# A change to a kernel

A Trainium2 kernel in raw Bass. Each change is traced through the code before it is run; then its result is given, and at the end why.

## The inputs

From the reference program:

~~~python
D_MODEL = 1024
BATCH = 1
SEQ = 512
DEPTH = 2
DEC_BATCH = 8
DEC_SEQ = 1
PAST_LEN = 1024
PAGE_SIZE = 128
N_HEADS = 8
N_KV = 2
HEAD_DIM = 64
GROUP = N_HEADS // N_KV
WINDOW = 128
BLOCK = WINDOW
GLA_HEADS = 4
GLA_DK = 64
GLA_DV = 128
GATE_RANK = 16
GATE_TAU = 16.0
CHUNK = 16
D_FF = 2816
N_EXPERTS = 8
TOP_K = 2
D_FF_EXPERT = 1408
N_DENSE = (DEPTH + 1) // 2
N_MOE = DEPTH // 2
EPS = 1e-6
Q_W = N_HEADS * HEAD_DIM
KV_W = N_KV * HEAD_DIM
GK_W = GLA_HEADS * GLA_DK
GV_W = GLA_HEADS * GLA_DV
PROJ_W = Q_W + 2 * KV_W + 2 * GK_W + 2 * GV_W + GATE_RANK + 2 * D_MODEL
kernel_name = 'hybrid_swa_gla_adaln_decode_step'
_drawn_inputs = setup_inputs
def setup_inputs(seed: int = 0) -> dict:
    key = jax.random.key(seed)
    ks = jax.random.split(key, 32)
    f32 = jnp.float32
    def nrm(k, shape, scale):
        return jax.random.normal(k, shape, f32) * scale
    cw = min(WINDOW, PAST_LEN)
    D = D_MODEL
    return {
        'x_prompt': nrm(ks[0], (BATCH, SEQ, D), 1.0),
        'x_sample': nrm(ks[1], (DEC_BATCH, DEC_SEQ, D), 1.0),
        'cache_k': nrm(ks[2], (DEPTH, DEC_BATCH, cw, N_KV, HEAD_DIM), 1.0),
        'cache_v': nrm(ks[3], (DEPTH, DEC_BATCH, cw, N_KV, HEAD_DIM), 1.0),
        'state_gla': nrm(ks[4], (DEPTH, DEC_BATCH, GLA_HEADS, GLA_DK, GLA_DV), 4.0),
        'c_prompt': nrm(ks[5], (BATCH, D), 1.0),
        'c_sample': nrm(ks[6], (DEC_BATCH, D), 1.0),
        'ada_w': nrm(ks[7], (DEPTH, D, 6 * D), 0.5 * D ** -0.5),
        'ada_b': nrm(ks[8], (DEPTH, 6 * D), 0.02),
        'norm1_g': 1.0 + nrm(ks[9], (DEPTH, D), 0.05),
        'norm2_g': 1.0 + nrm(ks[10], (DEPTH, D), 0.05),
        'w_in': nrm(ks[11], (DEPTH, D, PROJ_W), D ** -0.5),
        'q_norm_g': 1.0 + nrm(ks[12], (DEPTH, HEAD_DIM), 0.05),
        'k_norm_g': 1.0 + nrm(ks[13], (DEPTH, HEAD_DIM), 0.05),
        'attn_sinks': nrm(ks[14], (DEPTH, N_HEADS), 1.0),
        'gla_wa2': nrm(ks[15], (DEPTH, GATE_RANK, GK_W), GATE_RANK ** -0.5),
        'gla_ba': nrm(ks[16], (DEPTH, GK_W), 0.1),
        'gla_norm_g': 1.0 + nrm(ks[17], (DEPTH, GLA_DV), 0.05),
        'w_branch_a': nrm(ks[18], (DEPTH, Q_W, D), Q_W ** -0.5),
        'w_branch_b': nrm(ks[19], (DEPTH, GV_W, D), GV_W ** -0.5),
        'w_out': nrm(ks[20], (DEPTH, D, D), D ** -0.5),
        'ffn_w_gate': nrm(ks[21], (N_DENSE, D, D_FF), D ** -0.5),
        'ffn_w_up': nrm(ks[22], (N_DENSE, D, D_FF), D ** -0.5),
        'ffn_w_down': nrm(ks[23], (N_DENSE, D_FF, D), D_FF ** -0.5),
        'router_w': nrm(ks[24], (N_MOE, D, N_EXPERTS), D ** -0.5),
        'router_b': nrm(ks[25], (N_MOE, N_EXPERTS), 0.01),
        'moe_w_gate': nrm(ks[26], (N_MOE, N_EXPERTS, D, D_FF_EXPERT), D ** -0.5),
        'moe_w_up': nrm(ks[27], (N_MOE, N_EXPERTS, D, D_FF_EXPERT), D ** -0.5),
        'moe_w_down': nrm(ks[28], (N_MOE, N_EXPERTS, D_FF_EXPERT, D), D_FF_EXPERT ** -0.5),
    }
def setup_inputs(seed=0):
    import zlib
    import numpy as np
    out = dict(_drawn_inputs(seed))
    spreads = {}
    factors = {'q_norm_g': 8.0, 'attn_sinks': 20.65, 'gla_norm_g': 4.816, 'router_b': 5.544}
    for name, (base, spread) in spreads.items():
        noise = np.random.default_rng([zlib.crc32(name.encode()), seed]).standard_normal(out[name].shape)
        drawn = base * np.exp(spread * noise) if base else spread * noise
        out[name] = __import__('jax').numpy.asarray(drawn.astype(out[name].dtype))
    for name, factor in factors.items():
        out[name] = (out[name] * factor).astype(out[name].dtype)
    return out
~~~

## The kernel

This version passes the check below. Parts that the changes do not touch are left out, as marked.

~~~python
from contextlib import ExitStack
import numpy as np
import concourse.bass as bass
# ... lines 4 to 9 stand in the diff
P = 128
D = 1024
KT = D // P
T = 512
NS = 8
N = T + NS
HN = N // 2
L = 2
NB = T // P
# ... lines 19 to 22 left out
E = 8
FE = 11
SUB = 32
NI = P // SUB
EPS = 1e-6
SLOTS = 3
PAIRS = 3
ADA = 6 * KT
W1 = 15
# ... lines 32 to 42 stand in the diff
S_GN = S_QK + L * 2
S_SINK = S_GN + L
S_SINKC = S_SINK + L * NH
# ... lines 46 to 48 left out
def build(nc, xT, cT, wst, cst, sml, wa2, kcT, vc, st, yT, kp, vp, sp_, ks, vs, ss):
    ctx = ExitStack()
    with ctx:
        sems = {}
        def sem(name):
            if name not in sems:
                sems[name] = ctx.enter_context(nc.semaphore(name))
            return sems[name]
        pos = [(nc.sbuf_base + 31) // 32 * 32]
        def at(name, shape, dt, offset):
            return nc.alloc_sbuf_tensor_at(name, shape, dt, offset=offset)
        def fixed(name, shape, dt=F32):
            t = at(name, shape, dt, pos[0])
            n = 4 * int(np.prod(shape[1:]))
# ... lines 63 to 68 stand in the diff
        wh = fixed("wh", [P, SLOTS, 1024], F32R)
        wl = fixed("wl", [P, SLOTS, 1024], F32R)
        B0 = pos[0]
        Bh = fixed("Bh", [P, 8, N], F32R)
        Bl = fixed("Bl", [P, 8, N], F32R)
        Z0 = pos[0]
# ... lines 75 to 77 left out
        cs = fixed("cs", [P, C_END])
# ... lines 79 to 92 left out
        rt = at("rt", [P, N], F32, Z0 + 16640)
        ri = at("ri", [P, N], F32, Z0 + 18720)
        tn = at("tn", [P, KT, N], F32, G0)
        hf = at("hf", [P, KT, N], F32, G0 + 16640)
        hidh = at("hidh", [P, FE, N], F32R, Z0)
# ... lines 98 to 109 stand in the diff
        PT = at("PT", [P, 4, 512], F32, G0 + 8192)
        vtok = at("vtok", [P, NB, P], F32, G0 + 16384)
# ... lines 112 to 144 left out
        S = at("S", [P, NB, 2, 2, GV], F32, B0 + 16640 + 8320)
        ta = at("ta", [P, 2, N], F32, Z0 + 27040)
        mf = at("mf", [P, KT, N], F32, Z0 + 10400)
        ident = cs[:, C_ID:C_ID + P]
        ones = cs[:, C_ONE:C_ONE + P]
        blk = cs[:, C_BLK:C_BLK + P]
        U16 = cs[:, C_U:C_U + P]
        MSK = cs[:, C_M:C_M + P]
# ... lines 153 to 158 stand in the diff
        def two(ap):
            return ap.rearrange("p (a b) -> p a b", a=2)
        base = {}
        jobs = {}
        njobs = {}
        s = L * ADA
        j = 0
# ... lines 166 to 173 stand in the diff
                s += ns_
                j += nj
        assert s == TOTAL
        def slot(s0, k, i=0):
            return (s0 + k) % SLOTS, (s0 + k) // SLOTS + i
        def r_use(s0, k, i=0):
            return (s0 - L * ADA + k) // SLOTS + i
        def psj(j0, k, i=0):
            return (j0 + k) % PAIRS, (j0 + k) // PAIRS + i
        def products_read(eng, name, l):
            end = jobs[name, l] + njobs[name, l]
            for p in range(PAIRS):
                if (end - p + 2) // PAIRS:
                    eng.wait_ge(acc_free[p], (end - p + 2) // PAIRS)
        raw_full = [sem(f"raw_full{i}") for i in range(SLOTS)]
        ada_used = [sem(f"ada_used{i}") for i in range(SLOTS)]
        hi_made = [sem(f"hi_made{i}") for i in range(SLOTS)]
        split_made = [sem(f"split_made{i}") for i in range(SLOTS)]
# ... lines 192 to 204 stand in the diff
        @block.sync
        def _(sp):
            def slab(idx, j):
                sp.dma_start(raw[:, j, :], wst[idx, :, :]).then_inc(raw_full[j], 16)
            for j in range(SLOTS):
                slab(j, j)
            with sp.Fori(1, L * ADA // SLOTS) as i:
                for j in range(SLOTS):
                    sp.wait_ge(ada_used[j], i)
                    slab(i * SLOTS + j, j)
            n0 = L * ADA // SLOTS
# ... lines 216 to 231 stand in the diff
            pool.dma_start(c_in[:], cT).then_inc(sem("c_landed"), 16)
            pool.dma_start(sm[:], sml).then_inc(sem("small_in"), 16)
            pool.dma_start(cs[:], cst).then_inc(sem("const_in"), 16)
            pool.dma_start(wa[:], wa2).then_inc(sem("wa_in"), 16)
            outs = 0
            for l in range(L):
                pool.wait_ge(sem("Hh_made"), upto("Hh_made", l, KT))
                pool.wait_ge(sem("H_made"), upto("H_made", l, KT))
# ... lines 240 to 253 left out
                pool.dma_start(ss[l], Sst[:]).then_inc(sem("cache_out"), 16)
                pool.wait_ge(sem("S_made"), upto("S_made", l, NB))
# ... lines 256 to 262 stand in the diff
                pool.wait_ge(sem("S_out"), upto("S_out", l, 32))
            pool.wait_ge(sem("y_out"), 16)
        @block.tensor
        def _(pe):
            def blocks(todo):
                for sl, b, xh, xl, p, first, last, s_first, s_last in todo:
                    w_h, w_l = wh[:, sl, b * P:b * P + P], wl[:, sl, b * P:b * P + P]
                    for h in range(2):
                        out = ps[:, 2 * p + h, 0:HN]
                        cols = slice(h * HN, h * HN + HN)
# ... lines 273 to 278 left out
            def slab_ready(s0, k, i):
                sl, _ = slot(s0, k)
                pe.wait_ge(split_made[sl], r_use(s0, k, i) + 1)
                return sl, split_used[(sl - 1) % SLOTS]
            def free_pair(j0, k, i=0):
                p, u = psj(j0, k, i)
                if not (isinstance(u, int) and u == 0):
                    pe.wait_ge(acc_free[p], u)
                return p
            def product8(s0, j0, k, i, xh, xl):
                sl, before = slab_ready(s0, k, i)
# ... lines 290 to 292 left out
            def products8(name, l, n, xh, xl):
                s0, j0 = base[name, l], jobs[name, l]
# ... lines 295 to 300 left out
                for k in range(n // 3 * 3, n):
                    product8(s0, j0, k, 0, xh, xl)
            def plain(out_pair, lhsT, rhs, first, last):
                for h in range(2):
# ... lines 305 to 310 stand in the diff
                    for j in range(SLOTS):
                        pe.wait_ge(raw_full[j], 16 * i + 16 * (l * ADA // SLOTS + 1))
# ... lines 313 to 317 left out
            for l in range(L):
                def norm_sum(name, which):
                    j0 = jobs[name, l]
# ... lines 321 to 326 left out
                pe.wait_ge(sem("H_made"), upto("H_made", l, KT))
# ... lines 328 to 453 left out
                for n in range(NB):
                    for h in range(GH):
                        q, r = h // 2, h % 2
                        for i in range(NI):
                            rows = SUB * (i + 1)
# ... lines 459 to 484 left out
                s0, j0 = base["br", l], jobs["br", l]
                for mp in range(4):
                    for br in range(2):
                        sl, before = slab_ready(s0, 2 * mp + br, 0)
                        for m in range(2):
                            p = free_pair(j0, 4 * mp + 2 * br + m)
                            blocks([(sl, 4 * m + k, Bh[:, 4 * br + k, :], Bl[:, 4 * br + k, :], p, k == 0, k == 3,
                                     before if m == 0 and k == 0 else None, acc_full[p]) for k in range(4)])
# ... lines 493 to 517 stand in the diff
                        sl, before = slab_ready(s0, k, e * FE)
                        p, u = psj(j0, k)
                        pe.wait_ge(acc_free[p], u + e * 10)
                        blocks([(sl, b, Hh[:, b, :], Hl[:, b, :], p, b == 0, b == KT - 1,
                                 before if b == 0 else None, acc_full[p]) for b in range(KT)])
                    pe.wait_ge(sem("hid_made"), upto("hid_made", l, (e + 1) * FE))
                    for m in range(KT):
                        p, u = psj(j0, 2 * FE + m)
                        pe.wait_ge(acc_free[p], u + e * 10)
                        for k in range(FE):
                            bi = m * FE + k
                            if bi % KT == 0:
                                sl, before = slab_ready(s0, 2 * FE + bi // KT, e * FE)
# ... lines 531 to 533 left out
        def _(act):
            steps = [0]
            def link(inst):
                steps[0] += 1
                inst.then_inc(sem("act_step"), 1)
                act.wait_ge(sem("act_step"), steps[0])
            def split_high(s0, k, i=0):
                sl, u = slot(s0, k + LEAD, i)
                r = r_use(s0, k + LEAD, i)
                act.wait_ge(raw_full[sl], 16 * (u + 1))
                if sl == SLOTS - 1:
                    act.wait_ge(split_used[sl], r + 1)
                elif not (isinstance(r, int) and r == 0):
                    act.wait_ge(split_used[sl], r)
                act.activation(wh[:, sl, :], raw[:, sl, :], ACT.Copy).then_inc(hi_made[sl], 1)
            def take(j0, k, i=0):
# ... lines 550 to 555 stand in the diff
            act.wait_ge(sem("x_in"), 16)
            for l in range(L):
                ne = 2 if l == 0 else E
                def norm(name, which):
# ... lines 560 to 568 left out
                    act.activation(two(rt[:]), pair(p), ACT.Sqrt, bias=eps[:], scale=1.0 / D).then_inc(acc_free[p], 1)
                    if name == "n1" and l == 0:
                        act.wait_ge(sem("mod_made"), 2 * L)
                    for k in range(KT):
                        act.wait_ge(sem("tn_made"), upto("tn_made", l, which * KT + k + 1))
                        act.activation(hf[:, k, 0:T], tn[:, k, 0:T], ACT.Identity, bias=mod[:, l, (3 * which) * KT + k, 0:1],
# ... lines 575 to 580 stand in the diff
                if l == 0:
                    for k in range(LEAD):
                        split_high(first, k - LEAD)
                s0, j0 = base["w1", l], jobs["w1", l]
# ... lines 585 to 670 left out
                s0, j0 = base["w3", l], jobs["w3", l]
# ... lines 672 to 693 left out
                for k in range(8):
                    split_high(base["br", l], k)
                    if k % 2:
                        for m in (k - 1, k):
                            act.wait_ge(sem("mf_made"), upto("mf_made", l, m + 1))
                            act.activation(Hh[:, m, :], mf[:, m, :], ACT.Copy).then_inc(sem("Mh_made"), 1)
                for k in range(8):
                    split_high(base["wo", l], k)
# ... lines 702 to 712 stand in the diff
                        p, u = psj(j0, 2 * m)
                        act.wait_ge(acc_full[p], u + e * 10 + 1)
                        act.activation(two(sg[:, m % 2, :]), pair(p), ACT.Silu).then_inc(acc_free[p], 1)
                        split_high(s0, 2 * m + 1, e * FE)
                        p, u = psj(j0, 2 * m + 1)
                        act.wait_ge(acc_free[p], u + e * 10 + 1)
                        act.activation(hidh[:, m, :], hm[:, m % 3, :], ACT.Copy).then_inc(sem("hidh_made"), 1)
# ... lines 720 to 722 left out
        def _(dve):
            steps = [0]
            def link(inst):
                steps[0] += 1
                inst.then_inc(sem("dve_step"), 1)
                dve.wait_ge(sem("dve_step"), steps[0])
            def split_low(s0, k, i=0):
                sl, _ = slot(s0, k + LEAD, i)
# ... lines 731 to 733 left out
            def take(j0, k, i=0):
                p, u = psj(j0, k, i)
                dve.wait_ge(acc_full[p], u + 1)
                return p
            def bc(ap, n, axis=2):
                v = ap.unsqueeze(axis)
                return v.broadcast_to([n if i == axis else k for i, k in enumerate(v.shape)])
# ... lines 741 to 743 left out
            for l in range(L):
# ... lines 745 to 747 left out
                for w in range(2):
                    sc1 = mod[:, l, (3 * w + 1) * KT:(3 * w + 2) * KT, :]
                    dve.scalar_tensor_tensor(out=sc1, in0=sc1, scalar=1.0,
                                             in1=bc(sm[:, S_N + (2 * l + w) * KT:S_N + (2 * l + w + 1) * KT], 9),
                                             op0=ALU.add, op1=ALU.mult).then_inc(sem("mod_made"), 1)
            def add_residual(l, p, m, which, n_tmp):
                gi = (2 + 3 * which) * KT + m
                dve.scalar_tensor_tensor(out=x[:, m, 0:HN], in0=ps[:, 2 * p, 0:HN], scalar=mod[:, l, gi, 0:1],
                                         in1=x[:, m, 0:HN], op0=ALU.mult, op1=ALU.add)
                dve.scalar_tensor_tensor(out=x[:, m, HN:T], in0=ps[:, 2 * p + 1, 0:T - HN], scalar=mod[:, l, gi, 0:1],
                                         in1=x[:, m, HN:T], op0=ALU.mult, op1=ALU.add)
                dve.tensor_tensor(xs_tmp[:, m % 2, :], ps[:, 2 * p + 1, T - HN:HN], mod[:, l, gi, 1:9], ALU.mult
# ... lines 760 to 765 stand in the diff
            dve.wait_ge(sem("qg8_made"), 1)
            for l in range(L):
                ne = 2 if l == 0 else E
                def norm(name, which):
                    p, u = psj(jobs[name, l], 0)
                    dve.wait_ge(acc_free[p], u + 1)
                    link(dve.reciprocal(ri[:], rt[:]))
                    for k in range(KT):
                        dve.tensor_tensor(tn[:, k, :], x[:, k, :], ri[:], ALU.mult).then_inc(sem("tn_made"), 1)
                    dve.wait_ge(sem("tn_made"), upto("tn_made", l, (which + 1) * KT))
# ... lines 776 to 781 stand in the diff
                                          ).then_inc(sem("H_made"), 1)
                norm("n1", 0)
# ... lines 784 to 935 left out
                s0, j0 = base["br", l], jobs["br", l]
                for mp in range(4):
# ... lines 938 to 952 left out
                    for m in range(2):
                        dve.wait_ge(sem("Mh_made"), upto("Mh_made", l, 2 * mp + m + 1))
                        dve.tensor_tensor(Hl[:, 2 * mp + m, :], mf[:, 2 * mp + m, :], Hh[:, 2 * mp + m, :].bitcast(F32),
                                          ALU.subtract).then_inc(sem("M_made"), 1)
                s0, j0 = base["wo", l], jobs["wo", l]
                for k in range(KT):
# ... lines 959 to 964 stand in the diff
                    dve.wait_ge(sem("rl_done"), upto("rl_done", l, 1))
                    rb = sm[:, S_RB:S_RB + E]
# ... lines 967 to 971 left out
                    def choose(logits, best, chosen, tmp, i):
# ... lines 973 to 975 left out
                        link(dve.tensor_reduce(col(i + 1), tmp[:], AX, ALU.max))
                        link(dve.tensor_tensor(chosen[:], tmp[:], bc(col(i + 1), E), ALU.is_equal))
# ... lines 978 to 983 stand in the diff
                    link(dve.reciprocal(col(7), col(6)))
# ... lines 985 to 1009 stand in the diff
                        dve.tensor_tensor(two(hm[:, m % 3, :]), two(sg[:, m % 2, :]), pair(p), ALU.mult
                                          ).then_inc(acc_free[p], 1)
                        dve.wait_ge(sem("hidh_made"), upto("hidh_made", l, e * FE + m + 1))
                        dve.tensor_tensor(hidl[:, m, :], hm[:, m % 3, :], hidh[:, m, :].bitcast(F32), ALU.subtract
                                          ).then_inc(sem("hid_made"), 1)
# ... lines 1015 to 1021 left out
def slabs(inputs):
# ... lines 1023 to 1028 left out
    for l in range(L):
# ... lines 1030 to 1046 left out
            ex = [(inputs["ffn_w_gate"][0][:, e * hw:e * hw + hw], inputs["ffn_w_up"][0][:, e * hw:e * hw + hw],
                   inputs["ffn_w_down"][0][e * hw:e * hw + hw]) for e in range(2)]
        else:
            ex = [(inputs["moe_w_gate"][0, e], inputs["moe_w_up"][0, e], inputs["moe_w_down"][0, e]) for e in range(E)]
        for wg, wu, wd in ex:
# ... lines 1052 to 1059 stand in the diff
    c[:, C_ID:C_ID + P] = np.eye(P)
    c[:, C_ONE:C_ONE + P] = 1.0
# ... lines 1062 to 1064 left out
    slope = 2.0 ** -(np.arange(1, NH + 1, dtype=np.float64))
    dist = P + i[:, None] - np.arange(2 * P)[None]
    ok = (dist >= 0) & (dist <= P)
# ... lines 1068 to 1073 stand in the diff
    from concourse.bass_utils import run_bass_kernel_spmd as run
    v = {k: np.asarray(a) for k, a in inputs.items()}
# ... lines 1076 to 1115 left out
~~~

## The check

Each version is built for the chip and then run in the instruction-level simulator with its race detector on. The run must end, and the outputs must be finite and agree with the reference within bounds. A version can fail by a data race, a semaphore race, a deadlock, NaN or inf, wrong values, a read of memory that it has not written, or a refusal by the build. The simulator fills memory that was never written with NaN and refuses most reads of bytes that still belong to an earlier tile.

## Change 1, to the kernel above

~~~diff
--- before.py
+++ after.py
@@ -4,6 +4,7 @@
 from concourse import mybir
 F32 = mybir.dt.float32
 F32R = mybir.dt.float32r
+I32 = mybir.dt.int32
 ACT = mybir.ActivationFunctionType
 ALU = mybir.AluOpType
 AX = mybir.AxisListType.X
@@ -32,11 +33,15 @@
 W3 = 20
 Z_GA, Z_Q, Z_K, Z_V, Z_GQ, Z_GK, Z_GV = 0, 1, 5, 6, 7, 9, 11
 EXP_SLABS = 3 * FE
+CAP = 224
+CT = CAP // 2
+ITEM_JOBS = 1 + FE + 2 + KT + KT
+RING = 11
 LAYER_SLABS = [W1 + W3 + 8 + 8 + 2 * EXP_SLABS, W1 + W3 + 8 + 8 + E * EXP_SLABS]
 TOTAL = L * ADA + sum(LAYER_SLABS)
 LEAD = 2
-C_ID, C_ONE, C_BLK, C_U, C_M, C_BIAS, C_BS, C_RANK = 0, 128, 256, 384, 512, 640, 2688, 2824
-C_END = C_RANK + 8
+C_ID, C_ONE, C_BLK, C_U, C_M, C_BIAS, C_BS, C_RANK, C_SLOT = 0, 128, 256, 384, 512, 640, 2688, 2824, 2832
+C_END = C_SLOT + CAP
 S_ADAB = 0
 S_N = S_ADAB + L * ADA
 S_QK = S_N + L * 2 * KT
@@ -63,6 +68,7 @@
             pos[0] += (n + 31) // 32 * 32
             return t
         x = fixed("x", [P, KT, N])
+        H0 = pos[0]
         Hh = fixed("Hh", [P, KT, N], F32R)
         Hl = fixed("Hl", [P, KT, N], F32R)
         raw = fixed("raw", [P, SLOTS, 1024])
@@ -98,12 +104,26 @@
         hidl = at("hidl", [P, FE, N], F32R, Z0 + 22880)
         sg = at("sg", [P, 2, N], F32, Z0 + 45760)
         hm = at("hm", [P, 3, N], F32, Z0 + 49920)
-        gbc = at("gbc", [P, E, N], F32, B0)
-        GT = at("GT", [E, N], F32, B0 + 16640)
-        GTm = at("GTm", [E, E, N], F32, Z0)
-        lg = at("lg", [P, 5, E], F32, Z0 + 20800)
-        rr = [at(f"rr{i}", [P, 5, E], F32, Z0 + 21000 + 160 * i + 88) for i in range(8)]
-        r1 = [at(f"r1{i}", [P, 5, 1], F32, Z0 + 22624 + 32 * i) for i in range(10)]
+        XE = at("XE", [P, 2, KT, CAP], F32R, H0)
+        ST = at("ST", [P, 2, N], F32R, H0 + 14336)
+        Sel = at("Sel", [P, NB + 1, CAP], F32R, H0 + 18496)
+        sgm = at("sgm", [P, 3, CAP], F32, H0 + 22976)
+        hmm = at("hmm", [P, 3, CAP], F32, H0 + 25664)
+        slotw = at("slotw", [P, 2], F32, H0 + 28352)
+        slotpos = at("slotpos", [P, NB + 1, E + 1], F32, H0 + 28384)
+        chosen = at("chosen", [P, NB + 1, E], F32, H0 + 28576)
+        sweeps = at("sweeps", [P, 1], I32, H0 + 28736)
+        cnt = [at(f"cnt{i}", [P, 1], F32, H0 + 28768 + 32 * i) for i in range(4)]
+        more = at("more", [P, RING - SLOTS, 1024], F32, B0)
+        hTh = at("hTh", [P, NB + 1, D], F32R, Z0)
+        hTl = at("hTl", [P, NB + 1, D], F32R, Z0 + 20480)
+        heh = at("heh", [P, FE, CAP], F32R, Z0 + 40960)
+        hel = at("hel", [P, FE, CAP], F32R, Z0 + 50816)
+        Yh = at("Yh", [P, 2, D], F32R, Z0 + 40960)
+        Yl = at("Yl", [P, 2, D], F32R, Z0 + 49152)
+        lg = at("lg", [P, 5, E], F32, Z0 + 65536)
+        rr = [at(f"rr{i}", [P, 5, E], F32, Z0 + 65536 + 160 * (i + 1)) for i in range(8)]
+        r1 = [at(f"r1{i}", [P, 5, 1], F32, Z0 + 65536 + 1440 + 32 * i) for i in range(10)]
         qsq = at("qsq", [P, 5, N], F32, G0)
         qrt = at("qrt", [P, 5, N], F32, G0 + 10400)
         sc = at("sc", [P, NH, 256], F32, G0)
@@ -153,6 +173,7 @@
         biasT = cs[:, C_BIAS:C_BIAS + 2048].rearrange("p (h s) -> p h s", h=NH)
         biasS = cs[0:NS, C_BS:C_BS + 129]
         rank8 = cs[:, C_RANK:C_RANK + E]
+        slot_ids = cs[:, C_SLOT:C_SLOT + CAP]
         ps = ctx.enter_context(nc.psum_tensor("ps", [P, 8, 512], F32))
         def pair(p):
             return ps[:, 2 * p:2 * p + 2, 0:HN]
@@ -166,8 +187,8 @@
         for l in range(L):
             ne = 2 if l == 0 else E
             for name, ns_, nj in (("n1", 0, 1), ("w1", W1, W1), ("qk", 0, 5), ("w3", W3, W3), ("gn", 0, 4),
-                                  ("br", 8, 16), ("wo", 8, 8), ("n2", 0, 1), ("rt", 0, 8 if l else 0),
-                                  ("ff", ne * EXP_SLABS, ne * 30)):
+                                  ("br", 8, 16), ("wo", 8, 8), ("n2", 0, 1), ("ht", 0, NB + 1 if l else 0),
+                                  ("xe", 0, KT if l else 0), ("ff", ne * EXP_SLABS, ne * 30)):
                 base[name, l] = s
                 jobs[name, l] = j
                 njobs[name, l] = nj
@@ -192,13 +213,16 @@
         split_used = [sem(f"split_used{i}") for i in range(SLOTS)]
         acc_full = [sem(f"acc_full{i}") for i in range(PAIRS)]
         acc_free = [sem(f"acc_free{i}") for i in range(PAIRS)]
+        more_full = [sem(f"more_full{i}") for i in range(RING)]
+        def ring(f):
+            return raw[:, f, :] if f < SLOTS else more[:, f - SLOTS, :]
         PER_LAYER = dict(sq_made=2 * KT, tn_made=2 * KT, hf_made=2 * KT, hfs_made=2, Hh_made=2 * KT, H_made=2 * KT,
                          qsq_made=5, qk_made=5, kc_in=16, vc_in=16, st_in=16, cache_out=6 * 16, S_out=2 * 16,
                          sc_done=NB, soft_in=NB, exp_done=NB, p_made=NB, pt_done=NB, pta_copied=NB, ptb_copied=NB,
                          av_done=NB, avh_made=NB, av_read=NB, pT_made=2, dah_made=2, gvt_made=2, S_made=NB,
                          osq_made=GH, og_made=GH, Bh_made=GH, B_made=GH, mf_made=KT, Mh_made=KT, M_made=KT,
                          xs_made=3 * KT, hidh_made=2 * FE, hid_made=2 * FE,
-                         gated=0, rl_done=0, gate_made=0, gT_done=0, GTm_made=0, rt_exp_in=0, rt_exp=0)
+                         rl_done=0, rt_exp_in=0, rt_exp=0)
         def upto(name, l, n):
             return n + l * PER_LAYER.get(name, 1)
         block = ctx.enter_context(nc.Block())
@@ -216,16 +240,31 @@
             for j in range(SLOTS):
                 sp.wait_ge(ada_used[j], n0)
                 slab(L * ADA + j, j)
-            nr = (TOTAL - L * ADA) // SLOTS
+            ff = base["ff", L - 1]
+            nr = (ff - L * ADA) // SLOTS
             with sp.Fori(1, nr) as i:
                 for j in range(SLOTS):
                     sp.wait_ge(split_made[j], i)
                     slab((i + n0) * SLOTS + j, j)
             for j in range(LEAD):
                 sp.wait_ge(split_made[j], nr)
-                slab(TOTAL + j, j)
-            for j in range(LEAD):
-                sp.wait_ge(split_made[j], nr + 1)
+                slab(ff + j, j)
+            def expert_slab(e, k):
+                sp.dma_start(ring(k % RING), wst[ff + LEAD + EXP_SLABS * e + k, :, :]).then_inc(more_full[k % RING], 16)
+            def slot_split(k, i):
+                sp.wait_ge(split_made[(k - RING + LEAD) % SLOTS], r_use(ff, k - RING + LEAD, i * FE) + 1)
+            sp.wait_ge(sem("ring_open"), 1)
+            for k in range(RING):
+                expert_slab(0, k)
+            for k in range(RING, EXP_SLABS):
+                slot_split(k, 0)
+                expert_slab(0, k)
+            sp.wait_ge(sem("sweeps_made"), 1)
+            n_sweeps = sp.value_load(sweeps[0:1, 0:1], min_val=1, max_val=3)
+            with sp.Fori(1, n_sweeps * E) as i:
+                for k in range(EXP_SLABS):
+                    slot_split(k, i)
+                    expert_slab(i % E, k)
         @block.gpsimd
         def _(pool):
             pool.dma_start(x[:], xT).then_inc(sem("x_in"), 16)
@@ -256,7 +295,7 @@
                 for r in range(2):
                     hp = slice(64 * r, 64 * r + 64)
                     pool.dma_start(sp_[l, hp], S[hp, NB - 1, :, r, :]).then_inc(sem("S_out"), 16)
-            products_read(pool, "ff", L - 1)
+            pool.wait_ge(sem("x_final"), 1)
             pool.dma_start(yT, x[:]).then_inc(sem("y_out"), 16)
             for l in range(L):
                 pool.wait_ge(sem("cache_out"), upto("cache_out", l, 6 * 16))
@@ -305,6 +344,105 @@
                     mm = pe.matmul(ps[0:lhsT.shape[1], 2 * out_pair + h, 0:HN], lhsT, rhs[:, h * HN:h * HN + HN],
                                    start=first, stop=last)
                 return mm
+            def block_rows(n):
+                return P if n < NB else NS
+            def gather(job0, i, number):
+                pe.wait_ge(sem("Sel_made"), number)
+                for m in range(KT):
+                    p, u = psj(job0, m)
+                    pe.wait_ge(acc_free[p], u + i * (ITEM_JOBS // PAIRS))
+                    for q, part in enumerate((hTh, hTl)):
+                        for n in range(NB + 1):
+                            rows = block_rows(n)
+                            mm = pe.matmul(ps[:, 2 * p + q, 0:CAP], part[0:rows, n, m * P:m * P + P], Sel[0:rows, n, :],
+                                           start=n == 0, stop=n == NB)
+                    mm.then_inc(acc_full[p], 1)
+            def experts(l):
+                def to_tokens(n):
+                    rows = block_rows(n)
+                    p = free_pair(jobs["ht", l], n)
+                    for k in range(KT):
+                        mm = pe.transpose(ps[0:rows, 2 * p + k // 4, (k % 4) * P:(k % 4) * P + P],
+                                          hf[:, k, n * P:n * P + rows], ident)
+                    mm.then_inc(acc_full[p], 1)
+                for n in range(PAIRS):
+                    to_tokens(n)
+                pe.wait_ge(sem("chosen_made"), 1)
+                for n in range(NB + 1):
+                    rows = block_rows(n)
+                    for b in range(n):
+                        pe.matmul(ps[0:rows, 7, n * E:n * E + E], ones[:, 0:rows], chosen[:, b, :], start=b == 0, stop=False)
+                    pe.matmul(ps[0:rows, 7, n * E:n * E + E], MSK[0:rows, 0:rows], chosen[0:rows, n, :], start=n == 0, stop=True)
+                for n in range(NB + 1):
+                    rows = block_rows(n)
+                    mm = pe.matmul(ps[:, 7, (NB + 1) * E:(NB + 2) * E], ones[0:rows, :], chosen[0:rows, n, :],
+                                   start=n == 0, stop=n == NB)
+                mm.then_inc(sem("rank_done"), 1)
+                for n in range(PAIRS, NB + 1):
+                    to_tokens(n)
+                products_read(pe, "ht", l)
+                gather(jobs["xe", l], 0, 1)
+                pe.wait_ge(sem("sweeps_made"), 1)
+                n_sweeps = pe.value_load(sweeps[0:1, 0:1], min_val=1, max_val=3)
+                s0, j0 = base["ff", l], jobs["ff", l]
+                per_pair = ITEM_JOBS // PAIRS
+                with pe.Fori(0, n_sweeps) as c, pe.Fori(0, E) as e:
+                    i = c * E + e
+                    def open_pair(k):
+                        p, u = psj(j0, k)
+                        pe.wait_ge(acc_free[p], u + i * per_pair)
+                        return p
+                    p = open_pair(0)
+                    for t in range(2):
+                        cols = slice(t * CT, t * CT + CT)
+                        for n in range(NB + 1):
+                            rows = block_rows(n)
+                            pe.matmul(ps[0:CT, 7, t:t + 1], Sel[0:rows, n, cols].bitcast(F32),
+                                      rr[7][0:rows, n, bass.ds(e, 1)], start=n == 0, stop=n == NB)
+                        pe.transpose(ps[0:CT, 6, t * NS:t * NS + NS], Sel[0:NS, NB, cols].bitcast(F32), ident[0:NS, 0:NS])
+                    for t in range(2):
+                        for n in range(NB):
+                            mm = pe.transpose(ps[0:CT, 2 * p + t, n * P:n * P + P],
+                                              Sel[:, n, t * CT:t * CT + CT].bitcast(F32), ident)
+                    mm.then_inc(acc_full[p], 1)
+                    for m in range(FE):
+                        p = open_pair(1 + m)
+                        for q in range(2):
+                            sl, before = slab_ready(s0, 2 * m + q, i * FE)
+                            for b in range(KT):
+                                for r, (w, v) in enumerate(((wh, 0), (wh, 1), (wl, 0))):
+                                    mm = pe.matmul(ps[:, 2 * p + q, 0:CAP], w[:, sl, b * P:b * P + P], XE[:, v, b, :],
+                                                   start=b == 0 and r == 0, stop=b == KT - 1 and r == 2)
+                                    if b == 0 and r == 0:
+                                        mm.then_inc(before, 1)
+                        mm.then_inc(acc_full[p], 1)
+                    p2 = [open_pair(1 + FE + t) for t in range(2)]
+                    for k in range(FE):
+                        pe.wait_ge(sem("hid_made"), upto("hid_made", l, i * FE + k + 1))
+                        sl, before = slab_ready(s0, 2 * FE + k, i * FE)
+                        for t in range(2):
+                            for q in range(2):
+                                for r, (v, w) in enumerate(((heh, wh), (heh, wl), (hel, wh))):
+                                    mm = pe.matmul(ps[0:CT, 2 * p2[t] + q, :], v[:, k, t * CT:t * CT + CT],
+                                                   w[:, sl, q * 512:q * 512 + 512], start=k == 0 and r == 0,
+                                                   stop=k == FE - 1 and r == 2)
+                                    if t == 0 and q == 0 and r == 0:
+                                        mm.then_inc(before, 1)
+                            if k == FE - 1:
+                                mm.then_inc(acc_full[p2[t]], 1)
+                    gather(j0 + 3 + FE, i, i + 2)
+                    for t in range(2):
+                        p, u = psj(j0, 1 + FE + t)
+                        pe.wait_ge(acc_free[p], u + i * per_pair + 1)
+                    for m in range(KT):
+                        p = open_pair(3 + FE + KT + m)
+                        for h in range(2):
+                            for t in range(2):
+                                for r, v in enumerate((Yh, Yl)):
+                                    mm = pe.matmul(ps[:, 2 * p + h, 0:HN], v[0:CT, t, m * P:m * P + P],
+                                                   ST[0:CT, t, h * HN:h * HN + HN], start=t == 0 and r == 0,
+                                                   stop=t == 1 and r == 1)
+                        mm.then_inc(acc_full[p], 1)
             pe.wait_ge(sem("c_made"), 1)
             for l in range(L):
                 with pe.Fori(0, ADA // SLOTS) as i:
@@ -493,25 +631,20 @@
                 pe.wait_ge(sem("M_made"), upto("M_made", l, KT))
                 products8("wo", l, KT, Hh, Hl)
                 norm_sum("n2", 1)
-                pe.wait_ge(sem("H_made"), upto("H_made", l, 2 * KT))
-                if l == 1:
+                if l == 0:
+                    pe.wait_ge(sem("H_made"), upto("H_made", l, 2 * KT))
+                else:
+                    pe.wait_ge(sem("hf_made"), upto("hf_made", l, 2 * KT))
+                    pe.wait_ge(sem("hfs_made"), upto("hfs_made", l, 2))
                     for n in range(NB + 1):
                         rows = P if n < NB else NS
                         for k in range(KT):
                             mm = pe.matmul(ps[0:rows, 6, n * E:n * E + E], hf[:, k, n * P:n * P + rows],
                                            sm[:, S_RW + k * E:S_RW + k * E + E], start=k == 0, stop=k == KT - 1)
                     mm.then_inc(sem("rl_done"), 1)
-                    pe.wait_ge(sem("gate_made"), upto("gate_made", l, 1))
-                    for n in range(NB + 1):
-                        rows = P if n < NB else NS
-                        mm = pe.transpose(ps[0:E, 6 + (n == NB), (n % NB) * P:(n % NB) * P + rows], rr[7][0:rows, n, :],
-                                          ident[0:rows, 0:rows])
-                    mm.then_inc(sem("gT_done"), 1)
-                    pe.wait_ge(sem("GTm_made"), upto("GTm_made", l, 1))
-                    for e in range(E):
-                        p = free_pair(jobs["rt", l], e)
-                        plain(p, ones[0:E, :], GTm[:, e, :], True, True).then_inc(acc_full[p], 1)
-                ne = 2 if l == 0 else E
+                    experts(l)
+                    continue
+                ne = 2
                 s0, j0 = base["ff", l], jobs["ff", l]
                 with pe.Fori(0, ne) as e:
                     for k in range(2 * FE):
@@ -550,6 +683,62 @@
                 p, u = psj(j0, k, i)
                 act.wait_ge(acc_full[p], u + 1)
                 return p
+            def experts(l):
+                act.wait_ge(sem("rt_exp_in"), 1)
+                act.activation(r1[5][:], r1[4][:], ACT.Exp).then_inc(sem("rt_exp"), 1)
+                for n in range(NB + 1):
+                    rows = P if n < NB else NS
+                    p = take(jobs["ht", l], n)
+                    act.activation(hTh[0:rows, n, :].rearrange("p (a c) -> p a c", a=2), ps[0:rows, 2 * p:2 * p + 2, :], ACT.Copy
+                                   ).then_inc(sem("hTh_made"), 1)
+                def gathered(job0, i, m):
+                    p, u = psj(job0, m)
+                    act.wait_ge(acc_full[p], u + i * (ITEM_JOBS // PAIRS) + 1)
+                    act.activation(XE[:, :, m, :], ps[:, 2 * p:2 * p + 2, 0:CAP], ACT.Copy).then_inc(acc_free[p], 1)
+                for m in range(0, KT, 2):
+                    gathered(jobs["xe", l], 0, m)
+                act.wait_ge(sem("sweeps_made"), 1)
+                n_sweeps = act.value_load(sweeps[0:1, 0:1], min_val=1, max_val=3)
+                s0, j0 = base["ff", l], jobs["ff", l]
+                per_pair = ITEM_JOBS // PAIRS
+                with act.Fori(0, n_sweeps) as c, act.Fori(0, E) as e:
+                    i = c * E + e
+                    def full(k):
+                        p, u = psj(j0, k)
+                        act.wait_ge(acc_full[p], u + i * per_pair + 1)
+                        return p
+                    def expert_high(k):
+                        f = k % RING
+                        sl, _ = slot(s0, k + LEAD)
+                        act.wait_ge(more_full[f], 16 * (i * (EXP_SLABS // RING) + k // RING + 1))
+                        act.wait_ge(split_used[sl], r_use(s0, k + LEAD, i * FE) + (sl == SLOTS - 1))
+                        act.activation(wh[:, sl, :], ring(f), ACT.Copy).then_inc(hi_made[sl], 1)
+                    def hidden_high(m):
+                        p, u = psj(j0, 1 + m)
+                        act.wait_ge(acc_free[p], u + i * per_pair + 1)
+                        act.activation(heh[:, m, :], hmm[:, m % 3, :], ACT.Copy
+                                       ).then_inc(sem("hidh_made"), 1)
+                    p = full(0)
+                    act.activation(ST[0:CT, :, T:N], ps[0:CT, 6, 0:2 * NS].rearrange("p (t c) -> p t c", t=2), ACT.Copy)
+                    act.activation(ST[0:CT, :, 0:T], ps[0:CT, 2 * p:2 * p + 2, :], ACT.Copy).then_inc(acc_free[p], 1)
+                    for m in range(FE):
+                        expert_high(2 * m)
+                        if m:
+                            hidden_high(m - 1)
+                        expert_high(2 * m + 1)
+                        p = full(1 + m)
+                        act.activation(sgm[:, m % 3, :], ps[:, 2 * p, 0:CAP], ACT.Silu).then_inc(sem("silu_made"), 1)
+                    for k in range(FE):
+                        expert_high(2 * FE + k)
+                        if k == 0:
+                            hidden_high(FE - 1)
+                    act.wait_ge(sem("slotw_made"), i + 1)
+                    for t in range(2):
+                        p = full(1 + FE + t)
+                        act.activation(Yh[0:CT, t, :].rearrange("p (a c) -> p a c", a=2), ps[0:CT, 2 * p:2 * p + 2, :], ACT.Copy,
+                                       scale=slotw[0:CT, t:t + 1]).then_inc(sem("Yh_made"), 1)
+                    for m in range(0, KT, 2):
+                        gathered(j0 + 3 + FE, i, m)
             act.wait_ge(sem("c_landed"), 16)
             act.activation(c_act[:], c_in[:], ACT.Silu).then_inc(sem("c_made"), 1)
             first = base["w1", 0]
@@ -575,6 +764,8 @@
                                        scale=mod[:, l, (3 * which + 1) * KT + k, 0:1]).then_inc(sem("hf_made"), 1)
                     act.wait_ge(sem("hf_made"), upto("hf_made", l, (which + 1) * KT))
                     act.wait_ge(sem("hfs_made"), upto("hfs_made", l, which + 1))
+                    if l == 1 and which == 1:
+                        return
                     for k in range(KT):
                         act.activation(Hh[:, k, :], hf[:, k, :], ACT.Copy).then_inc(sem("Hh_made"), 1)
                 norm("n1", 0)
@@ -702,11 +893,8 @@
                 norm("n2", 1)
                 s0, j0 = base["ff", l], jobs["ff", l]
                 if l == 1:
-                    act.wait_ge(sem("rt_exp_in"), upto("rt_exp_in", l, 1))
-                    act.activation(r1[5][:], r1[4][:], ACT.Exp).then_inc(sem("rt_exp"), 1)
-                    for e in range(E):
-                        p = take(jobs["rt", l], e)
-                        act.activation(two(gbc[:, e, :]), pair(p), ACT.Copy).then_inc(acc_free[p], 1)
+                    experts(l)
+                    continue
                 with act.Fori(0, ne) as e:
                     for m in range(FE):
                         split_high(s0, 2 * m, e * FE)
@@ -760,6 +948,89 @@
                                   ).then_inc(sem("xs_made"), 1)
                 dve.wait_ge(sem("xs_made"), n_tmp)
                 dve.tensor_tensor(x[:, m, T:N], x[:, m, T:N], xs_tmp[:, m % 2, :], ALU.add).then_inc(acc_free[p], 1)
+            def experts(l):
+                dve.wait_ge(sem("rank_done"), 1)
+                link(dve.memset(slotpos[:], -1.0))
+                link(dve.tensor_tensor(slotpos[:, 0:NB, 0:E], chosen[:, 0:NB, :],
+                                       ps[:, 7, 0:NB * E].rearrange("p (n e) -> p n e", e=E), ALU.mult))
+                link(dve.tensor_tensor(slotpos[0:NS, NB, 0:E], chosen[0:NS, NB, :], ps[0:NS, 7, NB * E:NB * E + E], ALU.mult))
+                dve.tensor_scalar(slotpos[:, 0:NB, 0:E], slotpos[:, 0:NB, 0:E], -1.0, None, ALU.add)
+                link(dve.tensor_scalar(slotpos[0:NS, NB, 0:E], slotpos[0:NS, NB, 0:E], -1.0, None, ALU.add))
+                link(dve.tensor_scalar(slotpos[:, :, E:E + 1], slotpos[:, :, 0:1], -float(CAP), None, ALU.add))
+                link(dve.tensor_reduce(cnt[0][:], ps[:, 7, (NB + 1) * E:(NB + 2) * E], AX, ALU.max))
+                dve.tensor_scalar(cnt[1][:], cnt[0][:], CAP + 0.5, 1.0, ALU.is_gt, ALU.add)
+                link(dve.tensor_scalar(cnt[2][:], cnt[0][:], 2 * CAP + 0.5, None, ALU.is_gt))
+                dve.tensor_tensor(sweeps[:], cnt[1][:], cnt[2][:], ALU.add).then_inc(sem("sweeps_made"), 1)
+                def select(e):
+                    dve.tensor_tensor(Sel[:], bc(slot_ids, NB + 1, 1),
+                                      slotpos[:, :, bass.ds(e, 1)].broadcast_to([P, NB + 1, CAP]), ALU.is_equal
+                                      ).then_inc(sem("Sel_made"), 1)
+                select(0)
+                for n in range(NB + 1):
+                    rows = P if n < NB else NS
+                    p = take(jobs["ht", l], n)
+                    dve.wait_ge(sem("hTh_made"), n + 1)
+                    dve.tensor_tensor(hTl[0:rows, n, :].rearrange("p (a c) -> p a c", a=2), ps[0:rows, 2 * p:2 * p + 2, :],
+                                      hTh[0:rows, n, :].rearrange("p (a c) -> p a c", a=2).bitcast(F32), ALU.subtract
+                                      ).then_inc(acc_free[p], 1)
+                def gathered(job0, i, m):
+                    p, u = psj(job0, m)
+                    dve.wait_ge(acc_full[p], u + i * (ITEM_JOBS // PAIRS) + 1)
+                    dve.tensor_copy(XE[:, :, m, :], ps[:, 2 * p:2 * p + 2, 0:CAP]).then_inc(acc_free[p], 1)
+                for m in range(1, KT, 2):
+                    gathered(jobs["xe", l], 0, m)
+                dve.wait_ge(sem("sweeps_made"), 1)
+                n_sweeps = dve.value_load(sweeps[0:1, 0:1], min_val=1, max_val=3)
+                s0, j0 = base["ff", l], jobs["ff", l]
+                per_pair = ITEM_JOBS // PAIRS
+                with dve.Fori(0, n_sweeps) as c:
+                    with dve.Fori(0, E) as e:
+                        i = c * E + e
+                        def full(k):
+                            p, u = psj(j0, k)
+                            dve.wait_ge(acc_full[p], u + i * per_pair + 1)
+                            return p
+                        def expert_low(k):
+                            sl, _ = slot(s0, k + LEAD)
+                            dve.wait_ge(hi_made[sl], r_use(s0, k + LEAD, i * FE) + 1)
+                            dve.tensor_tensor(wl[:, sl, :], ring(k % RING), wh[:, sl, :].bitcast(F32), ALU.subtract
+                                              ).then_inc(split_made[sl], 1)
+                        def hidden_low(m):
+                            dve.wait_ge(sem("hidh_made"), upto("hidh_made", l, i * FE + m + 1))
+                            dve.tensor_tensor(hel[:, m, :], hmm[:, m % 3, :], heh[:, m, :].bitcast(F32), ALU.subtract
+                                              ).then_inc(sem("hid_made"), 1)
+                        full(0)
+                        dve.tensor_copy(slotw[0:CT, :], ps[0:CT, 7, 0:2]).then_inc(sem("slotw_made"), 1)
+                        for m in range(FE):
+                            expert_low(2 * m)
+                            if m:
+                                hidden_low(m - 1)
+                            if m == 2:
+                                select(e + 1)
+                            expert_low(2 * m + 1)
+                            p = full(1 + m)
+                            dve.wait_ge(sem("silu_made"), i * FE + m + 1)
+                            dve.tensor_tensor(hmm[:, m % 3, :], sgm[:, m % 3, :], ps[:, 2 * p + 1, 0:CAP], ALU.mult
+                                              ).then_inc(acc_free[p], 1)
+                        for k in range(FE):
+                            expert_low(2 * FE + k)
+                            if k == 0:
+                                hidden_low(FE - 1)
+                        for t in range(2):
+                            p = full(1 + FE + t)
+                            dve.wait_ge(sem("Yh_made"), i * 2 + t + 1)
+                            dve.scalar_tensor_tensor(out=Yl[0:CT, t, :].rearrange("p (a c) -> p a c", a=2),
+                                                     in0=ps[0:CT, 2 * p:2 * p + 2, :], scalar=slotw[0:CT, t:t + 1],
+                                                     in1=Yh[0:CT, t, :].rearrange("p (a c) -> p a c", a=2).bitcast(F32),
+                                                     op0=ALU.mult, op1=ALU.subtract).then_inc(acc_free[p], 1)
+                        for m in range(1, KT, 2):
+                            gathered(j0 + 3 + FE, i, m)
+                        for m in range(KT):
+                            p = full(3 + FE + KT + m)
+                            add_residual(l, p, m, 1, i * KT + upto("xs_made", l, KT + m + 1))
+                    dve.tensor_scalar(slotpos[:], slotpos[:], -float(CAP), None, ALU.add).then_inc(sem("slotpos_moved"), 1)
+                    dve.wait_ge(sem("slotpos_moved"), c + 1)
+                dve.memset(cnt[0][:], 0.0).then_inc(sem("x_final"), 1)
             dve.wait_ge(sem("x_in"), 16)
             dve.wait_ge(sem("const_in"), 16)
             dve.wait_ge(sem("mod_made"), 2 * L)
@@ -776,6 +1047,8 @@
                     link(dve.tensor_tensor(hf[:, :, T:N], tn[:, :, T:N], mod[:, l, (3 * which + 1) * KT:(3 * which + 2) * KT, 1:9], ALU.mult))
                     dve.tensor_tensor(hf[:, :, T:N], hf[:, :, T:N], mod[:, l, 3 * which * KT:(3 * which + 1) * KT, 1:9], ALU.add
                                       ).then_inc(sem("hfs_made"), 1)
+                    if l == 1 and which == 1:
+                        return
                     for k in range(KT):
                         dve.wait_ge(sem("Hh_made"), upto("Hh_made", l, which * KT + k + 1))
                         dve.tensor_tensor(Hl[:, k, :], hf[:, k, :], Hh[:, k, :].bitcast(F32), ALU.subtract
@@ -959,6 +1232,8 @@
                     split_low(s0, k)
                     p = take(j0, k)
                     add_residual(l, p, k, 0, upto("xs_made", l, k + 1))
+                if l == 1:
+                    dve.memset(cnt[0][:], 0.0).then_inc(sem("ring_open"), 1)
                 norm("n2", 1)
                 if l == 1:
                     link(dve.memset(lg[:], 0.0))
@@ -978,6 +1253,7 @@
                     choose(lg, None, rr[0], rr[1], 0)
                     link(dve.scalar_tensor_tensor(out=rr[2][:], in0=rr[0][:], scalar=-3.0e38, in1=lg[:], op0=ALU.mult, op1=ALU.add))
                     choose(rr[2], None, rr[3], rr[4], 2)
+                    dve.tensor_tensor(chosen[:], rr[0][:], rr[3][:], ALU.add).then_inc(sem("chosen_made"), 1)
                     dve.tensor_tensor(col(4), col(2), col(0), ALU.subtract).then_inc(sem("rt_exp_in"), 1)
                     dve.wait_ge(sem("rt_exp"), upto("rt_exp", l, 1))
                     link(dve.tensor_scalar(col(6), col(5), 1.0, None, ALU.add))
@@ -985,25 +1261,15 @@
                     link(dve.tensor_tensor(col(8), col(5), col(7), ALU.mult))
                     dve.tensor_tensor(rr[5][:], rr[0][:], bc(col(7), E), ALU.mult)
                     link(dve.tensor_tensor(rr[6][:], rr[3][:], bc(col(8), E), ALU.mult))
-                    dve.tensor_tensor(rr[7][:], rr[5][:], rr[6][:], ALU.add).then_inc(sem("gate_made"), 1)
-                    dve.wait_ge(sem("gT_done"), upto("gT_done", l, 1))
-                    dve.tensor_copy(GT[:, 0:T], ps[0:E, 6, :])
-                    link(dve.tensor_copy(GT[:, T:N], ps[0:E, 7, 0:NS]))
-                    for e in range(E):
-                        mm = dve.tensor_scalar(GTm[:, e, :], GT[:], ident[0:E, e:e + 1], None, ALU.mult)
-                    mm.then_inc(sem("GTm_made"), 1)
-                    products_read(dve, "rt", l)
+                    link(dve.tensor_tensor(rr[7][:], rr[5][:], rr[6][:], ALU.add))
+                    experts(l)
+                    continue
                 s0, j0 = base["ff", l], jobs["ff", l]
                 with dve.Fori(0, ne) as e:
                     for m in range(FE):
                         split_low(s0, 2 * m, e * FE)
                         p, u = psj(j0, 2 * m)
                         dve.wait_ge(acc_free[p], u + e * 10 + 1)
-                        if l == 1:
-                            dve.tensor_tensor(sg[:, m % 2, :], sg[:, m % 2, :],
-                                              gbc[:, bass.ds(e, 1), :].rearrange("p o n -> p (o n)"), ALU.mult
-                                              ).then_inc(sem("gated"), 1)
-                            dve.wait_ge(sem("gated"), upto("gated", l, e * FE + m + 1))
                         split_low(s0, 2 * m + 1, e * FE)
                         p, u = psj(j0, 2 * m + 1)
                         dve.wait_ge(acc_full[p], u + e * 10 + 1)
@@ -1052,8 +1318,9 @@
             out.append(np.stack([blocks(wg, None, None), blocks(wu, None, None)], axis=1).reshape(2 * FE, P, D))
             d = blocks(wd, None, None).reshape(KT, P, FE, P).transpose(0, 2, 1, 3).reshape(FE, KT, P, P)
             out.append(d.transpose(0, 2, 1, 3).reshape(FE, P, D))
-    out.append(np.zeros((LEAD, P, D), np.float32))
-    return np.concatenate(out, axis=0)
+    experts = sum(a.shape[0] for a in out) - E * EXP_SLABS
+    flat = np.concatenate(out, axis=0)
+    return np.concatenate([flat, flat[experts:experts + LEAD]], axis=0)
 def constants():
     c = np.zeros((P, C_END), np.float32)
     i = np.arange(P)
@@ -1068,6 +1335,7 @@
     c[:, C_BIAS:C_BIAS + NH * 2 * P] = np.where(ok[:, None], -slope[None, :, None] * dist[:, None], -1.0e30).reshape(P, -1)
     c[0:NH, C_BS:C_BS + 129] = -slope[:, None] * (P - np.arange(129))[None]
     c[:, C_RANK:C_RANK + E] = E - np.arange(E)
+    c[:, C_SLOT:C_SLOT + CAP] = np.arange(CAP)
     return c
 def kernel(**inputs):
     import concourse.bacc as bacc
~~~

### Trace

1. Hunks, in order.
   - Constants: `I32`, `CAP = 224`, `CT = 112`, `ITEM_JOBS = 1+11+2+8+8 = 30`, `RING = 11`; `cs` grows by 896 bytes.
   - Buffers: `XE`, `ST`, `Sel`, `sgm`, `hmm`, `slotw`, `slotpos`, `chosen`, `sweeps`, `cnt` over `Hh`/`Hl`. `more` over `Bh`/`Bl`. `hTh`, `hTl`, `heh`, `hel`, `Yh`, `Yl`, `lg`, `rr`, `r1` over Z0.
   - Jobs: "rt" becomes "ht" (5) and "xe" (8). Semaphores `more_full` are added.
   - SP: ring of 11 slabs, `ring_open`, `sweeps`, loop over items.
   - Pool: `y` waits for `x_final`.
   - PE: `gather`, `experts`; banks 6 and 7 as scratch, pairs 0 to 2.
   - ACT and DVE: their `experts`, an early return from `norm` at l=1, removal of the gating.
   - Host: the tail repeats the first two expert slabs; `slot_ids` constant.

2. H region in bytes: `XE` 0..14336, `ST` ..18496, `Sel` ..22976, `sgm` ..25664, `hmm` ..28352, `slotw` ..28360, `slotpos` 28384..28564, `chosen` 28576..28736, `sweeps` 28736, `cnt` 28768..28868. `Hh` plus `Hl` is 33280, so it fits with no overlap. Are `Hh`/`Hl` still being read at the first write? That write is `dve.memset(cnt[0][:], 0.0)`, after eight `take` calls on "wo", so PE has finished the last product. Closed.

3. Slabs. ff = 96+117+51 = 264, and 264-96 = 168 = 56*3, so expert slabs start in slot 0. `slab(ff + j, j)` fills raw slots 0 and 1. Ring entries 0..2 reuse raw: are ff and ff+1 already split? `split_low` for "wo" k=6 and 7 precedes the `ring_open` memset on DVE, whose queue is strict FIFO by the Trainium skill's PSUM page. `more` spans 32768 bytes of `Bh`/`Bl` (33280), and the "br" products have been consumed by then. Closed.

4. Ring counts. Item i, entry k: ACT waits for `16 * (i*3 + k//11 + 1)`. Each entry receives 3 loads per item. `slot_split(0, i)` names index -9, which is the preceding item's entry 22, the previous holder of ring slot 0. Each in-flight DMA has its own semaphore. At e=7, entries 31 and 32 read TOTAL and TOTAL+1, the repeated tail. Closed.

5. Weight slots. `expert_high(0)` targets slot 2 and waits `split_used[2] >= 56+1`; the 57th increment comes from relative slab 168's first matmul. PE can issue that matmul because slabs ff and ff+1 were split ahead. ACT has already freed job 0. No cycle is seen.

6. PSUM. Each item frees 30 jobs, 10 per pair, so `u + i*10` holds. Bank 7 at item i+1: `open_pair(0)` needs frees from late jobs in item i, after DVE's `slotw` copy. The rank groups in bank 7 finish one after another, so a later `start` clears no bits that are still needed. Bank 6 is read by ACT before job 0 is freed. In `full(1+m)`, ACT reads bank 2p, and DVE waits `silu_made` before bank 2p+1. Closed.

7. Selection. `select(0)` makes count 1 and item i's `select(e + 1)` makes i+2; `gather(..., i, i + 2)` agrees. At e=7 the index is 8, the extra column E, set to column 0 minus CAP. DVE rewrites `Sel` only after `full(0)` to `full(2)`, so the transposes and weight sums that read the old `Sel` are over. Rows 8..127 of block NB are -1 by the memset and never match. The construction of `MSK` is in left-out lines.

8. Job 0 to hidden. `hidden_high(m)` waits for the free of job 1+m, so `hmm` exists. `hmm[m % 3]` is rewritten three steps later, after `hidden_low(m)` waited for `hidh_made`. `XE` is rewritten on `acc_full` of gather jobs, which PE finishes after all gate and up matmuls. Closed.

9. Z region. `heh` is Z0+40960 with 896 bytes per k, so `heh[:, 10]` is 49920..50816. `hel` is 50816..60672. `Yh` t=0 is 40960..45056, t=1 is 45056..49152. `Yl` t=0 is 49152..53248, t=1 is 53248..57344. `Yl` thus lies over `heh`. Is every read of `heh` over when `Yl` t=0 is written?

10. PE's last down step, k=10: t=0 does q=0,1 with r=0..2, then `mm.then_inc(acc_full[p2[t]], 1)` for t=0. After that it starts t=1, whose r=0 and r=1 matmuls read `heh[:, 10, 112:224]`, bytes 50368..50816. Only then does `acc_full[p2[1]]` rise.
    DVE at t=0 does `p = full(1 + FE + t)`, which is job 12 only, then `dve.wait_ge(sem("Yh_made"), i * 2 + t + 1)`, then writes `Yl[0:CT, 0, :]`, bytes 49152..53248, partitions 0..111. That covers the bytes t=1 still reads.

11. Could another wait imply t=1? `Yh_made` at t=0 comes from ACT after `slotw_made` and `full(12)`, both earlier than t=1. DVE's `expert_low(32)` follows `hi_made` of `expert_high(32)`: index 34, slot 1, `split_used[1] >= 67`. Relative slab 200 (k=10) supplies the 67th increment, on its first matmul, with t=0, q=0, r=0. That also precedes t=1. The hidden and `hid_made` waits point the other way. So no chain runs from PE's t=1 reads to DVE's t=0 write. ACT's `Yh` copy of 1024 elements only delays DVE; a delay is not an order.

12. Remaining overlaps. `Yh` t=0 and t=1 cover `heh` k=0..9 only; k=9 ends before k=10 in PE order. `Yl` t=0 also covers `hel` k=0..2, long read. `hel` k=10 at 59776..60672 lies outside `Yl`. The single exposed piece is `heh` k=10, t=1. In the next item, `heh` is written after PE's jobs of that item, past the `Yh`/`Yl` reads. `xs_made` counts are i*8 + 24 + 8 + m + 1, consistent.

13. Weighing. The counts, PSUM use and ring close. The placement of `lg` at Z0+65536 against the hidden region sizes cannot be judged. The certain fault is the unordered pair `Yl[0:CT, 0]` (DVE write) against `heh[:, 10, 112:224]` (PE read), present in every item from the first. The forecast is a data race in SBUF.

Verdict before the run: it fails with a data race (chance of passing: 14 in 100).

### Result

The version failed with a data race.

~~~text
RaceCondition: Single-core race (core 0)
READ(XE_85) without proper synchronization with prior op WRITE(XE_85) which is DVE instruction #789, but this READ is only synchronized with DVE instructions through #788.
Prior Instruction I-9840 : DVE TensorCopy wait:S[acc_full2]>=71 out=[dt.float32r@XE_85_set+1568:[[3584, 128], [1792, 2], [1, 224]]] in=[dt.float32@ps_set+2048:[[4096, 128], [512, 2], [1, 224]]]  update:S[acc_free2]++1
Current Instruction I-6161 :  PE Matmult out=[dt.float32@ps_set+1024:[[4096, 128], [1, 224]]] in=[dt.float32r@XE_85_set+1568:[[3584, 128], [1, 224]], dt.float32r@wh_53_set+896:[[3072, 128], [1, 128]]] start_tensor_calc=False stop_tensor_calc=False tile_size=(128, 128) tile_position=(0, 0) 
~~~

## Trying a fix

The message names the DVE copy into `XE[:, :, 7, :]` (element offset 1568 = 7*224), which waits `acc_full2` >= 71, and the PE matmul that reads `XE[:, 0, 7, :]` into offset 1024, bank 2. The "xe" jobs are 205 to 212, so m=7 is job 212 on pair 2; the first gate product is job 214 on pair 1. PE's only waits there are `open_pair(0)` and `open_pair(1)`, which cover m=5 and m=6. The free of m=7 is awaited only by `open_pair(2)`, after the gate matmuls have read all eight columns. Change 1 sends `gather(jobs["xe", l], 0, 1)` into the loop with no wait for its last copies; later gathers are covered by the opens of jobs 22 to 24. PE needs every "xe" free before the loop. Steps 9 to 11 separately found `Yl` over `heh[:, 10]`; placing `Yl` from 50816 cures that too.

~~~diff
--- before.py
+++ after.py
@@ -121,5 +121,5 @@
         hel = at("hel", [P, FE, CAP], F32R, Z0 + 50816)
         Yh = at("Yh", [P, 2, D], F32R, Z0 + 40960)
-        Yl = at("Yl", [P, 2, D], F32R, Z0 + 49152)
+        Yl = at("Yl", [P, 2, D], F32R, Z0 + 50816)
         lg = at("lg", [P, 5, E], F32, Z0 + 65536)
         rr = [at(f"rr{i}", [P, 5, E], F32, Z0 + 65536 + 160 * (i + 1)) for i in range(8)]
@@ -383,4 +383,5 @@
                 products_read(pe, "ht", l)
                 gather(jobs["xe", l], 0, 1)
+                products_read(pe, "xe", l)
                 pe.wait_ge(sem("sweeps_made"), 1)
                 n_sweeps = pe.value_load(sweeps[0:1, 0:1], min_val=1, max_val=3)
~~~

`products_read` waits for 71 frees on each pair, exactly jobs 0 to 212, and the copies it awaits need nothing later from PE, so no cycle arises. `Yl` becomes 50816..59008, inside `hel` k=0 to 9, whose reads precede the `acc_full` of job 12; `hel[:, 10]` starts at 59776. The remaining risk is a fault later in the expert loop, or in the overlap of `more` with `S`, where the protecting wait is likely in left-out lines. Chance of passing: 70 in 100.

The patched version gave wrong values.

~~~text
output 0 (1, 512, 1024): relative error 1.857e-01 (under 2e-2 is asked for); farthest at (0, 329, 993): -1.5274560451507568 for 2.239650011062622
output 1 (8, 1, 1024): relative error 1.723e-01 (under 2e-2 is asked for); farthest at (3, 0, 161): -0.35249918699264526 for 1.643852949142456
output 2 (2, 1, 128, 2, 64): relative error 2.633e-06 (under 2e-2 is asked for); farthest at (1, 0, 11, 0, 14): -1.7893218994140625 for -1.7893439531326294
output 3 (2, 1, 128, 2, 64): relative error 2.717e-06 (under 2e-2 is asked for); farthest at (1, 0, 62, 0, 55): -1.957679033279419 for -1.9577016830444336
output 4 (2, 1, 4, 64, 128): relative error 4.905e-06 (under 2e-2 is asked for); farthest at (0, 0, 1, 8, 63): 10.588393211364746 for 10.588547706604004
output 5 (2, 8, 128, 2, 64): relative error 1.980e-07 (under 2e-2 is asked for); farthest at (1, 0, 127, 0, 36): 2.152523994445801 for 2.152538299560547
[cut]
~~~

### A second try, on top of the first

The first try held: no race is reported, and a second fault that the race hid now shows. Outputs 0 and 1 are off by 0.186 and 0.172; outputs 2 to 5, not built from the last feed-forward, agree, and the rest is cut. In `slabs`, `reshape(FE, KT, P, P)` packs the down blocks by `bi = m * FE + k`, eight to a slab, as the old loop reads them: slab 0 holds m=0, k=0 to 7. Change 1 makes PE in layer 1 read `w[:, sl, q * 512:q * 512 + 512]` at step k as one hidden block k by all 1024 output columns, yet leaves that packing. So `heh[:, k]` meets weights of other hidden blocks. Layer 1 needs slab k as (p, m, c), `transpose(2, 1, 0, 3)`. Layer 0 still runs the old loop, so its packing stays.

~~~diff
--- before.py
+++ after.py
@@ -1318,6 +1318,10 @@
         for wg, wu, wd in ex:
             out.append(np.stack([blocks(wg, None, None), blocks(wu, None, None)], axis=1).reshape(2 * FE, P, D))
-            d = blocks(wd, None, None).reshape(KT, P, FE, P).transpose(0, 2, 1, 3).reshape(FE, KT, P, P)
-            out.append(d.transpose(0, 2, 1, 3).reshape(FE, P, D))
+            d = blocks(wd, None, None).reshape(KT, P, FE, P)
+            if l == 0:
+                d = d.transpose(0, 2, 1, 3).reshape(FE, KT, P, P).transpose(0, 2, 1, 3)
+            else:
+                d = d.transpose(2, 1, 0, 3)
+            out.append(d.reshape(FE, P, D))
     experts = sum(a.shape[0] for a in out) - E * EXP_SLABS
     flat = np.concatenate(out, axis=0)
~~~

Layer 1's slab k becomes rows k*128 to k*128+127 of `wd`, columns in order, which is what the down product multiplies by `heh[:, k]`. Layer 0's array is unchanged, and so are slab counts and the repeated gate and up tail. The axis order of `blocks` is read from the old `reshape(KT, P, FE, P)`, its body being left out. A further value fault, such as the likely form of `MSK`, could remain behind this one. Chance of passing: 88 in 100.

The patched version passed the check.

The last run reports neither a race nor wrong values; the `Yl` race was read from the code and no message ever named it. The patched version was not run on a chip. The patch cures. PE needs the last "xe" free only before the first gate product; placed before the loop, `products_read` also holds job 0's transposes behind it. The `Yl` move was not run alone; DVE could instead await job 13 before t=0. "PE's only waits there" is too narrow: PE also waits `sweeps_made`, which DVE raises before its gather copies, and `slab_ready` waits `split_made`. The axis order of `blocks`, the `MSK` form and the wait guarding `S` were inferred, their lines being left out.

## Why change 1 failed

Rule, from the code: a wait that opens a pair for a job proves the jobs of that pair, and none later than the job three earlier. The old loop read `Hh` and `Hl` behind `H_made`, a semaphore of the data itself; change 1 put `XE` there and left PE the pair waits alone. `slab_ready` adds nothing at first: slabs k=0 and 1 were split ahead under `LEAD = 2`, before the gather copies.

The second fault has its own rule: a host array is packed for one loop order, so a consumer that reads a slab along another axis needs its packing changed with it. No wait and no race check sees such a mismatch; only the comparison of values does.

The overview page of the Trainium skill says engines run in parallel and synchronise only by semaphores, so a chip could multiply old bytes. Whether PE overtakes the copy on one was not run.

The trace in hindsight. The forecast of a data race in SBUF was right, but it rested on another pair than the one reported: steps 9 to 11 named `Yl` over `heh[:, 10]`, not `XE`. Step 8 decided the miss: it ended "Closed." on `XE` after testing only the rewrite, and never asked what orders PE's first read after the last gather copies.

The named pair is real by the code, since DVE awaited job 12 only. The first message does not reach it, and alone it was not run. The patched version lacks it, since `Yl` from Z0+50816 no longer meets `heh`, and `hel[:, 10]` lies above its end. The `lg` placement in step 13 rested on unseen bounds; the passing run raised no fault there.

The trace also missed the host packing of the down slabs. Step 1 lists only the tail and `slot_ids` for the host, and step 13 finds the counts, PSUM use and ring closed without asking what a slab holds. The run with the races mended showed that fault as wrong values, and the run with layer 1 repacked passed.

To carry over. When rotating pair waits also guard an SBUF operand filled from those pairs, check the last chunks at the phase change: a wait that opens a pair covers no job later than the one a rotation back, and operands prepared ahead carry no later order. When a loop reads a weight slab along a new axis, check the host packing as well.
